# A change to a kernel

A Trainium2 kernel in raw Bass. Each change is traced through the code before it is run; then its result is given, and at the end why.

## The inputs

From the reference program:

~~~python
D_MODEL = 1024
BATCH = 1
SEQ = 1024
DEPTH = 1
DEC_BATCH = 8
DEC_SEQ = 8
PAST_LEN = 256
PAGE_SIZE = 128
POOL_WIDTH = D_MODEL // 4
SGU_WIDTH = D_MODEL // 4
ATT_WIDTH = D_MODEL // 2
MIX_WIDTH = POOL_WIDTH + SGU_WIDTH + ATT_WIDTH
POOL_WINDOWS = (2, 4, 8, 16)
POOL_GROUPS = len(POOL_WINDOWS)
POOL_GROUP_DIM = POOL_WIDTH // POOL_GROUPS
POOL_WMAX = max(POOL_WINDOWS)
POOL_BUF = POOL_WMAX - 1
SGU_GROUPS = 4
SGU_GROUP_DIM = SGU_WIDTH // SGU_GROUPS
SGU_CHUNK = 128
N_HEADS = 8
HEAD_DIM = ATT_WIDTH // N_HEADS
N_KV = 2
REP = N_HEADS // N_KV
N_BRANCH = 3
CMP_BLOCK = 32
CMP_HIDDEN = 2 * HEAD_DIM
SEL_BLOCK = 64
CMP_PER_SEL = SEL_BLOCK // CMP_BLOCK
N_SEL = 16
WINDOW = 512
Q_BLOCK = 128
FORCED_SCORE = 1e4
IN_WIDTH = POOL_WIDTH + 2 * SGU_WIDTH + ATT_WIDTH + N_BRANCH * 2 * N_KV * HEAD_DIM + N_HEADS * N_BRANCH
N_BUCKETS = 32
REL_MAX_DIST = 128
N_EXPERTS = 16
N_GROUPS = 4
EXPERTS_PER_GROUP = N_EXPERTS // N_GROUPS
TOP_K = 2
D_EXPERT = 512
LN_EPS = 1e-5
~~~

The reference program's inputs, by name, type and shape:

~~~text
x_prompt: float32 [1, 1024, 1024]
x_sample: float32 [8, 8, 1024]
cache_cmp_kv: float32 [1, 20, 128, 2, 2, 64]
cache_sel_kv: float32 [1, 20, 128, 2, 2, 64]
state_win_kv: float32 [1, 8, 256, 2, 2, 64]
state_pool: float32 [1, 8, 15, 256]
page_table: int32 [8, 2]
c_prompt: float32 [1, 1024]
c_sample: float32 [8, 1024]
w_in: float32 [1, 1024, 2072]
w_out: float32 [1, 1024, 1024]
pool_w: float32 [1, 4, 64, 64]
pool_scale: float32 [1, 256]
sgu_ln_g: float32 [1, 256]
sgu_ln_b: float32 [1, 256]
sgu_w: float32 [1, 4, 128, 128]
sgu_b: float32 [1, 4, 128]
cmp_pe: float32 [1, 2, 32, 64]
cmp_w1: float32 [1, 2, 2048, 128]
cmp_w2: float32 [1, 2, 128, 64]
rel_bias: float32 [32, 8]
w_mod: float32 [1, 1024, 6144]
b_mod: float32 [1, 6144]
ln_g: float32 [1, 2, 1024]
ln_b: float32 [1, 2, 1024]
router_w: float32 [1024, 16]
router_b: float32 [16]
moe_w_gate: float32 [1, 16, 1024, 512]
moe_w_up: float32 [1, 16, 1024, 512]
moe_w_down: float32 [1, 16, 512, 1024]
~~~

## The kernel

This version passes the check below. Parts that the changes do not touch are left out, as marked.

~~~python
import math
from contextlib import ExitStack
import numpy as np
import concourse.bass as bass
from concourse import mybir
F32, F32R, BF16, I32 = mybir.dt.float32, mybir.dt.float32r, mybir.dt.bfloat16, mybir.dt.int32
ALU, ACT, AX = mybir.AluOpType, mybir.ActivationFunctionType, mybir.AxisListType
P = 128
D = 1024
KT = D // P
SEQ, NB, JS = 1024, 8, 8
NS = NB * JS
NP_TILES = SEQ // P
NT = NP_TILES + 1
TOK = SEQ + NS
PAST, PAGE = 256, 128
NPAGE = PAST // PAGE
PW = 256
WINDOWS = (2, 4, 8, 16)
PBUF = 15
HD, NKV, REP, NH = 64, 2, 4, 8
KVW = 2 * NKV * HD
Q0 = 3 * PW
KV0 = Q0 + NH * HD
G0 = KV0 + 3 * KVW
IN_W = G0 + 3 * NH
CB, NC_P, NC_S = 32, SEQ // 32, PAST // 32
# ... lines 28 to 33 stand in the diff
NEG = -1e30
BIG = 1e30
MAX_SLOTS = (2 * TOK + NE * (MB - 1) + NE - 1) // MB
SCALE = HD ** -0.5
W_, MIX_ = 0, KT * IN_W
L_ = MIX_ + KT * TOK
QT_ = L_ + NH * D
KT_ = QT_ + 4 * TOK
VS_ = KT_ + 2 * TOK
KVR_ = VS_ + NT * 256
XH_ = KVR_ + 2 * 3 * KVW
S1_ = XH_ + 3 * D
CPH_ = S1_ + 2816
END_ = CPH_ + 2304
KEEP = 640
ZR_ = MIX_ + 4 * TOK
PART = KT * DE
# ... lines 51 to 59 left out
def constants():
    c = {}
    r = np.arange(P)
    ident = np.eye(P)
# ... lines 64 to 125 left out
def allocate(c, drop, *tensors):
    for _ in range(drop):
        c.stacks.pop().close()
    c.stacks.append(ExitStack())
    return [c.stacks[-1].enter_context(c.nc.sbuf_tensor(name, [P, n], kind)) for name, n, kind in tensors]
# ... lines 131 to 145 left out
def setup(nc, ctx, t):
# ... lines 147 to 149 left out
    c.psum = ctx.enter_context(nc.psum_tensor("psum", [P, 8 * 512], F32))
    c.sem = lambda name: ctx.enter_context(nc.semaphore(name))
    c.early = []
    def early_sem(name):
        c.early.append(nc.alloc_semaphore(name))
        return c.early[-1]
    c.early_sem = early_sem
    def view(off, *dims):
        n = 1
        for d in dims:
            n *= d
        assert off >= L_ or off + n <= L_
        a = c.low[:, off:off + n] if off < L_ else c.high[:, off - L_:off - L_ + n]
        names = "abcd"[:len(dims)]
        if len(dims) == 1:
            return a
        lhs = " ".join(names)
        return a.rearrange(f"p ({lhs}) -> p {lhs}", **{k: d for k, d in zip(names, dims)})
    c.view = view
    c.bank = lambda b, n=512: c.psum[:, b * 512:b * 512 + n]
    keep = c.keep
    c.ident = keep[:, 0:P]
# ... lines 172 to 174 left out
    c.page = ctx.enter_context(nc.sbuf_tensor("page", [1, NB * NPAGE], I32))
# ... lines 176 to 179 left out
    c.slot_e = ctx.enter_context(nc.sbuf_tensor("slot_e", [1, MAX_SLOTS], I32))
    c.start_e = ctx.enter_context(nc.sbuf_tensor("start_e", [1, NE + 1], I32))
# ... lines 182 to 188 stand in the diff
    c.w_in = view(W_, KT, IN_W)
    c.mix = view(MIX_, KT, TOK)
    c.bias = view(L_, NH, D)
# ... lines 192 to 204 stand in the diff
    c.x_in, c.out_done, c.cph_in, c.page_in = c.sem("x_in"), c.sem("out_done"), c.sem("cph_in"), c.sem("page_in")
    c.out_total = 0
    c.raw_in, c.lo_done, c.reloads = [c.sem(f"raw_in{p}") for p in range(3)], [c.sem(f"lo_done{p}") for p in range(3)], c.sem("reloads")
    o = 0
    c.pool_w = view(S1_, 4, HD); o += 4 * HD
    c.pool_sc = view(S1_ + o, 2); o += 2
    c.sgu_wT = view(S1_ + o, 4, P); o += 4 * P
    c.sgu_wS = view(S1_ + o, 4, NS); o += 4 * NS
    c.sgu_b = view(S1_ + o, 4); o += 4
    c.sgu_bS = view(S1_ + o, 4); o += 4
    c.lnv_g = view(S1_ + o, PW); o += PW
    c.lnv_b = view(S1_ + o, PW); o += PW
    c.vn = [view(S1_ + o + PW * s, PW) for s in range(2)]; o += 2 * PW
# ... lines 218 to 379 stand in the diff
    zuv = [c.view(ZR_ + 3 * PW + 2 * PW * s, 2, PW) for s in range(2)]
    kv = [c.view(KVR_ + 3 * KVW * s, 3, 2, P) for s in range(2)]
    dT = c.view(ZR_ + 3840, 4, P)
    first, same, prev = (c.cph1[:, 512 * n:512 * n + 512].rearrange("p (g t) -> p g t", g=4) for n in range(3))
# ... lines 384 to 394 left out
    c.bias_in = c.sem("bias_in")
    smp = NP_TILES
    n_kv_out = [0, 0]
# ... lines 398 to 415 stand in the diff
                sp.dma_start(t["o_win_s"][0, b, PAST - JS:PAST].rearrange("s a g d -> s (a g d)"),
                             kv[smp % 2][rows, 2, :, :].rearrange("p a d -> p (a d)")).then_inc(rows_out, 16)
                sp.dma_start(t["o_pool_s"][0, b, PBUF - JS:PBUF, :], zp[smp % 3][rows, :]).then_inc(rows_out, 16)
# ... lines 419 to 430 stand in the diff
                    c.out_total += 32
                pool.wait_ge(z_act, 3 * i + 3)
# ... lines 433 to 435 left out
                if i < smp:
                    outs = [("o_cmp_p", 0), ("o_sel_p", 1)] + ([("o_win_p", 2)] if i >= 4 else [])
                    for name, br in outs:
                        r0 = (i - 4 if br == 2 else i) * P
                        dst = t[name][0, 0, r0:r0 + P].rearrange("s a g d -> s (a g d)")
                        pool.dma_start(dst, kv[s][:, br, :, :].rearrange("p a d -> p (a d)")).then_inc(kv_out[s], 16)
                        n_kv_out[s] += 1
                else:
                    for name, br in (("o_cmp_s", 0), ("o_sel_s", 1)):
                        pool.dma_start(t[name][0].rearrange("b s a g d -> (b s) (a g d)"),
                                       kv[s][0:NS, br, :, :].rearrange("p a d -> p (a d)")).then_inc(kv_out[s], 16)
                        n_kv_out[s] += 1
                if i == smp - 1:
                    pool.dma_start(t["o_pool_p"][0, 0], zp[i % 3][P - PBUF:P, :]).then_inc(p_out, 16)
                if i == smp:
                    pool.wait_ge(vn_ready, NT)
# ... lines 452 to 463 stand in the diff
        total = [0, 0]
        for i in range(NT):
            total[i % 2] += (2 if i < 4 else 3) if i < smp else 2
# ... lines 467 to 472 stand in the diff
                if i >= 1:
                    pe.wait_ge(h_act, i)
# ... lines 475 to 479 left out
            def chunk(i, n):
                T = tile_rows(i)
                a, w = W_CHUNKS[n]
                if i == 0:
                    pe.wait_ge(c.w_in_in[n], 16)
# ... lines 485 to 494 left out
                for k in range(KT):
                    mm = pe.matmul(c.bank(2 + n % 2)[0:T, 0:w], hT[i % 2][:, k, 0:T], c.w_in[:, k, a:a + w],
                                   start=(k == 0), stop=(k == KT - 1))
                mm.then_inc(z_ready, 1)
# ... lines 499 to 524 stand in the diff
                    if i == 0:
# ... lines 526 to 551 left out
            def gating_out(i):
                T = tile_rows(i)
                pe.wait_ge(sgo_ready, i + 1)
# ... lines 555 to 560 stand in the diff
                if i + 1 < NT:
# ... lines 562 to 564 left out
                if i >= 1:
# ... lines 566 to 571 stand in the diff
                    chunk(i, 2)
# ... lines 573 to 584 left out
        def _(act):
            def h_part(i):
# ... lines 587 to 589 left out
                for k in range(4):
# ... lines 591 to 596 stand in the diff
                if i + 1 < smp:
# ... lines 598 to 601 left out
                    act.wait_ge(sgo_ready, i - 1)
# ... lines 603 to 608 stand in the diff
                    act.wait_ge(kT_ready, i - 1)
# ... lines 610 to 616 left out
        def _(dve):
# ... lines 618 to 622 left out
            def h_part(i):
# ... lines 624 to 632 left out
                for k in range(KT):
                    src = c.bank(k // 4)[:, (k % 4) * P:(k % 4) * P + NS].rearrange("p (b j) -> p b j", b=NB)
                    dst = hT[i % 2][:, k, 0:NS].rearrange("p (b j) -> p b j", b=NB)
                    scale = c.modT[:, KT + k, 1:9].unsqueeze(2).to_broadcast([P, NB, JS])
                    shift = c.modT[:, k, 1:9].unsqueeze(2).to_broadcast([P, NB, JS])
# ... lines 638 to 648 stand in the diff
                    dve.tensor_copy(c.kT[:, :, last * P:last * P + T],
                                    c.bank(7, 256).rearrange("p (b t) -> p b t", b=2)[:, :, 0:T]).then_inc(kT_evac, 1)
                if i < NT:
                    Ti = tile_rows(i)
                    dve.wait_ge(z_ready, 4 * i + 2)
                    dve.tensor_copy(zuv[i % 2][0:Ti, 1, :], c.bank(3)[0:Ti, 0:PW]).then_inc(z_dve, 1)
                if i >= 1:
                    dve.wait_ge(pd_ready, i)
                    if i >= 2:
                        dve.wait_ge(po_ready, i - 1)
# ... lines 659 to 664 stand in the diff
                    a.then_inc(po_evac, 1)
                    if i < NT and i % 2 == 0:
                        mod_vector(c, dve, i // 2 + 1)
                    bias = c.sgu_b if last < smp else c.sgu_bS
# ... lines 669 to 674 left out
                    dve.tensor_tensor(c.sgo[0:T, :], c.sgo[0:T, :], zuv[last % 2][0:T, 0, :], ALU.mult).then_inc(sgo_ready, 1)
# ... lines 676 to 678 left out
                if i < NT:
# ... lines 680 to 688 left out
                    dve.tensor_tensor(vn, vn, c.lnv_b[0:Ti, :], ALU.add).then_inc(vn_ready, 1)
# ... lines 690 to 695 left out
def block_compression(c):
    nc, t, sem = c.nc, c.t, c.early_sem
# ... lines 698 to 725 left out
    with nc.Block() as block:
        @block.sync
        def _(sp):
            sp.dma_start(pe_n[0:32, :], t["cmp_pe"][0].rearrange("s (c q) d -> (s c) (q d)", q=2)).then_inc(pe_in, 16)
            for n in range(tiles):
                if n >= 3:
                    sp.wait_ge(nt_ps, n - 2)
                dst = nat[n % 3]
                if n < 4:
                    src = t["o_cmp_p"][0, 0, n * 256:(n + 1) * 256].rearrange("(p q) s g d -> p q (s g) d", q=2)
                    for q in range(2):
                        sp.dma_start(dst[:, :, q, :], src[:, q]).then_inc(nat_in[n % 3], 16)
                else:
                    b = n - 4
                    for pg in range(NPAGE):
                        at = b * NPAGE + pg
                        page = sp.value_load(c.page[0:1, at:at + 1], min_val=0, max_val=t["cache_cmp_kv"].shape[1] - 1)
                        src = t["cache_cmp_kv"][0, bass.ds(page, 1)].rearrange("n (p q) s g d -> p q (n s g) d", q=2)
                        for q in range(2):
                            sp.dma_start(dst[64 * pg:64 * pg + 64, :, q, :], src[:, q]).then_inc(nat_in[n % 3], 16)
# ... lines 746 to 782 left out
        def _(act):
            for s in range(2):
                act.wait_ge(hid_ps, s + 1)
                act.activation(hid[:, s, :, :].rearrange("p g n -> p (g n)"), c.bank(2 + s)[:, 0:2 * nblk],
                               ACT.Gelu_apprx_tanh).then_inc(hid_ev, 1)
            act.activation(c.gates[:, 0:NP_TILES, :].rearrange("p a b -> p (a b)"),
                           c.gates[:, 0:NP_TILES, :].rearrange("p a b -> p (a b)"), ACT.Sigmoid).then_inc(c.gate_done, 1)
            act.activation(c.gates[0:NS, NP_TILES, :], c.gates[0:NS, NP_TILES, :], ACT.Sigmoid).then_inc(c.gate_done, 1)
# ... lines 791 to 817 left out
def block_decode_attention(c):
    nc, t, sem = c.nc, c.t, c.early_sem
# ... lines 820 to 823 left out
    WK = PAST + NS
# ... lines 825 to 832 left out
    pbuf = [c.view(o + WK * s, WK) for s in range(2)]; o += 2 * WK
# ... lines 834 to 843 left out
    with nc.Block() as block:
        @block.sync
        def _(sp):
            for at in range(NB * NPAGE):
                page = sp.value_load(c.page[0:1, at:at + 1], min_val=0, max_val=t["cache_sel_kv"].shape[1] - 1)
                sp.dma_start(nat_sel[:, at, :], t["cache_sel_kv"][0, bass.ds(page, 1)].rearrange("n s a g d -> s (n a g d)"))\
# ... lines 850 to 856 stand in the diff
                    pe.matmul(c.bank(6 + g)[:, 0:264], selr[0:JS, r, :], c.bias[0:JS, 4 * g + r, 640:904],
                              start=(r == 0), stop=(r == REP - 1))
                for r in range(REP):
                    mm = pe.matmul(c.bank(6 + g)[:, 272:280], selr[0:JS, r, :],
# ... lines 861 to 878 left out
            def scores(u):
# ... lines 880 to 888 left out
                if br == 0:
                    pe.matmul(c.bank(u % 2)[:, 0:NS], q, c.kcS[lo:lo + HD, NC_P:], start=True, stop=True).then_inc(s_ps, 1)
# ... lines 891 to 905 left out
            def values(u):
# ... lines 907 to 913 left out
                if br == 0:
                    pe.matmul(out, pT[u % 2][0:NS, 0, :], c.vcS[0:NS, g, :], start=True, stop=True).then_inc(o_ps, 1)
# ... lines 916 to 934 left out
            for g in range(2):
                for half in range(2):
                    pe.wait_ge(a2_ev, 1)
                    pe.transpose(c.bank(6 + g)[:, half * P:(half + 1) * P],
                                 acc2[:, g, half, :, :].rearrange("p a d -> p (a d)"), c.ident).then_inc(f_ps, 1)
        @block.scalar
        def _(act):
            for u, (br, g, half) in enumerate(units):
                w = NS if br == 0 else WK
                act.wait_ge(s_ev, u + 1)
                act.activation(pbuf[u % 2][:, 0:w], pbuf[u % 2][:, 0:w], ACT.Exp, bias=mx[:, u:u + 1], scale=-1.0,
                               accum_out=sm[:, u:u + 1]).then_inc(e_ev, 1)
        @block.vector
        def _(dve):
# ... lines 949 to 959 left out
            for g in range(2):
                dve.wait_ge(bs_ps, g + 1)
                for half in range(2):
                    dve.tensor_copy(bS[:, g, half, 0:PAST], c.bank(6 + g)[:, 0:PAST])
                    for dst, at in ((bS[:, g, half, PAST:], PAST), (bC[:, g, half, :], 272)):
                        dst = dst.rearrange("p (b j) -> p b j", b=NB)
                        src = c.bank(6 + g)[:, at:at + JS].unsqueeze(1).to_broadcast([P, NB, JS])
# ... lines 967 to 974 left out
            for n in range(8):
                dve.wait_ge(kt_ps, n + 1)
                dst = kTs[1 - n // 4][:, :, :].rearrange("p b s -> p (b s)")[:, (n % 4) * 512:(n % 4) * 512 + 512]
                dve.tensor_copy(dst, c.bank(2 + n % 2)).then_inc(kt_ev, 1)
            def soft(u):
# ... lines 980 to 984 left out
                bias = bC if br == 0 else bS
# ... lines 986 to 1022 left out
            for g in range(2):
                for half in range(2):
                    dve.wait_ge(f_ps, 2 * g + half + 1)
                for r in range(REP):
                    h = REP * g + r
                    lo = HD * (h % 2)
                    src = c.bank(6 + g)[lo:lo + HD, 0:256].rearrange("p (b r j) -> p b r j", b=NB, r=REP)[:, :, r, :]
# ... lines 1030 to 1035 left out
    nc, t, sem = c.nc, c.t, c.sem
# ... lines 1037 to 1075 left out
        def _(sp):
            sp.dma_start(c.w_out, t["w_out"][0].rearrange("(k p) n -> p k n", p=P)).then_inc(c.w_out_in, 16)
# ... lines 1078 to 1170 left out
        def _(pool):
            for i in range(NP_TILES):
                tile = slice(i * P, (i + 1) * P)
                for g in range(NKV):
                    own, other = slice(HD * g, HD * g + HD), slice(HD - HD * g, 2 * HD - HD * g)
                    pool.memset(kz[other, :, g, tile], 0.0).then_inc(kz_done, 1)
                    pool.tensor_copy(kz[own, :, g, tile], c.kT[own, :, tile]).then_inc(kz_done, 1)
# ... lines 1178 to 1277 left out
def row_broadcast(ap, offset, n, rows=P):
    return bass.AP(tensor=ap.tensor, offset=offset, ap=[[0, rows], [1, n]])
def sample_rows(c, v):
    return bass.AP(tensor=c.mod_d.tensor, offset=6 * D + v * D, ap=[[6 * D, NB], [0, JS], [1, D]])
def block_output(c):
    nc, t, sem = c.nc, c.t, c.sem
# ... lines 1284 to 1300 left out
        sem(n) for n in ("oo_ps", "oo_ev", "o_st", "o_sq", "o_nrm", "x1_a", "x1_ready", "h2_ready", "ot_ps", "ot_act",
                         "ot_dve", "r_ps", "r_ev", "o_link", "rs_done"))
# ... lines 1303 to 1403 left out
        def _(pool):
            pool.wait_ge(ln_in, 32)
            for i in range(NT):
                T = tile_rows(i)
                pool.wait_ge(nrm, i + 1)
                pool.tensor_tensor(x1[i % 2][0:T, :], x1[i % 2][0:T, :], lng[0:T, :], ALU.mult).then_inc(x1_a, 1)
                pool.wait_ge(x1_a, i + 1)
                pool.tensor_tensor(x1[i % 2][0:T, :], x1[i % 2][0:T, :], lnb[0:T, :], ALU.add).then_inc(x1_ready, 1)
            pool.wait_ge(x1_ready, NT)
# ... lines 1413 to 1484 left out
    nc, t, sem = c.nc, c.t, c.sem
# ... lines 1486 to 1493 left out
    strict, key16, key4, limits, before, slot_n, tok_id, place_n = (
        new(*d) for d in ((P,), (NE,), (4,), (8,), (NE, NE), (MAX_SLOTS + 1,), (NT,), (P,)))
# ... lines 1496 to 1506 left out
        sem(n) for n in ("sig_ready", "cnt_ready", "cnt_ps", "dest_ready", "ids_ps", "tab_ready", "r_link"))
    with nc.Block() as block:
        @block.sync
        def _(sp):
            sp.dma_start(consts, t["cph4"]).then_inc(c.cph_in, 16)
            load_expert(c, sp, 0)
        @block.scalar
        def _(act):
            act.activation(s, c.logits, ACT.Sigmoid).then_inc(sg, 1)
# ... lines 1516 to 1603 left out
        def _(pe):
            pe.wait_ge(cnt_ready, 1)
            flat = m.rearrange("p i e -> p (i e)")
            pe.matmul(c.bank(0)[:, 0:NT * NE], strict, flat, start=True, stop=True)
            pe.matmul(c.bank(1)[:, 0:NT * NE], ones, flat, start=True, stop=True).then_inc(cnt_ps, 1)
            pe.wait_ge(dest_ready, 1)
            for n in range(2 * NT):
                T = tile_rows(n // 2)
                mm = pe.matmul(c.bank(2)[:, 0:MAX_SLOTS + 1], one_place[0:T, n], one_slot[0:T, n], start=n == 0, stop=n == 2 * NT - 1)
            mm.then_inc(ids_ps, 1)
# ... lines 1614 to 1619 left out
        src = c.t[name][0, e].rearrange("(k p) f -> p k f", p=P) if isinstance(e, int) else \
            c.t[name][0, bass.ds(e, 1)].rearrange("a (k p) f -> p (a k) f", p=P)
        dst = c.raw[:, PART * p:PART * (p + 1)].rearrange("p (k f) -> p k f", k=nk)
        sp.dma_start(dst, src).then_inc(c.raw_in[p], 16)
def block_experts(c):
    nc, t, sem = c.nc, c.t, c.sem
# ... lines 1626 to 1631 left out
        sem(n) for n in ("xb_in", "x8_ps", "x8_hi", "x8_lo", "gate8_done", "up8_done", "down8_done", "silu8", "a_ready",
                         "a_ps", "a_hi", "a_lo", "y_act", "y_dve", "y_out", "id_set", "fetches", "fill_out", "filled"))
# ... lines 1634 to 1664 left out
    with nc.Block() as block:
        @block.sync
        def _(sp):
            with sp.Fori(1, NE) as e:
                load_expert(c, sp, e)
            with sp.Fori(0, slots(sp)):
                sp.sem_inc(fill_out, 16)
            with sp.Fori(slots(sp), MAX_SLOTS + 1) as n:
                sp.dma_start(c.y_d[bass.ds(n * MB + MB, MB), :].rearrange("p (a b) -> p a b", b=P),
                             c.ident.unsqueeze(1).to_broadcast([P, KT, P])).then_inc(fill_out, 16)
                sp.wait_ge(fill_out, n * 16 + 16)
                sp.sem_inc(filled, 1)
        @block.gpsimd
        def _(pool):
            def fetch(s, first):
                ins = pool.tensor_copy(c.id_now[:, :], c.ids_i[:, 0:1] if first else c.ids_i[:, bass.ds(s, 1)])
                ins.then_inc(id_set, 1)
                pool.wait_ge(id_set, s + 1)
                pool.sem_inc(fetches, 1)
                pool.indirect_dma_start(xb, None, c.h2_d, bass.IndirectOffsetOnAxis(ap=c.id_now[:, 0:1], axis=0)).then_inc(xb_in, 16)
            fetch(0, True)
            with pool.Fori(1, slots(pool) + 1) as s:
                pool.wait_ge(x_ps, s)
                fetch(s, False)
            pool.wait_ge(xb_in, slots(pool) * 16 + 16)
# ... lines 1690 to 1792 left out
        def _(dve):
            def split(p, e, odd, begun):
                for h in range(2):
                    dve.wait_ge(hi_done[p], e * 2 + 1 + h)
                    o, at = PART * p + h * PART // 2, place(p, odd) + h * PART // 2
# ... lines 1798 to 1832 left out
def block_combine(c):
    nc, t, sem = c.nc, c.t, c.sem
# ... lines 1835 to 1849 left out
        sem(n) for n in ("b9_done", "d9_done", "y9_sum", "g29_done", "a9_done", "s9_ready", "s9_sq", "s9_rs", "n9_done", "g9_done", "l9"))
    smp = NP_TILES
    with nc.Block() as block:
        @block.tensor
        def _(pe):
            for i in range(NT):
                T = tile_rows(i)
                pe.wait_ge(d_done, i + 1)
                pe.wait_ge(y_in[i % RY], 32 * (i // RY + 1))
                if i >= 4:
                    pe.wait_ge(g2_done, i - 3)
                for n in range(2):
                    for k in range(2):
                        mm = pe.matmul(c.bank(2 * (i % 4) + n)[0:T, :], diag[0:T, i, k, 0:T],
                                       yy[i % RY][k][0:T, 512 * n:512 * n + 512], start=(k == 0), stop=(k == 1))
                mm.then_inc(y_sum, 1)
        @block.gpsimd
        def _(pool):
# ... lines 1868 to 1876 left out
            for i in range(NT):
# ... lines 1878 to 1882 left out
                pool.tensor_tensor(out, out, lng2[0:T, :], ALU.mult).then_inc(g_done, 1)
# ... lines 1884 to 1886 left out
        def _(act):
            for i in range(NT):
                T = tile_rows(i)
                for k in range(2):
                    a = act.activation(diag[0:T, i, k, :], c.ident[0:T, :], ACT.Identity, scale=c.xw[0:T, i, k:k + 1])
                a.then_inc(d_done, 1)
            for i in range(NT):
                T = tile_rows(i)
                q = st[:, 24 * (i % 2):24 * (i % 2) + 24]
                act.wait_ge(st_ready, i + 1)
                act.activation(q[0:T, 16:17], q[0:T, 13:14], ACT.Sqrt).then_inc(sq, 1)
                act.wait_ge(rs_done, i + 1)
                if i >= 3:
                    act.wait_ge(done[i % 3], 16 * (i // 3))
                act.activation(nrm[i % 3][0:T, :], acc[i % 2][0:T, :], ACT.Identity, bias=q[0:T, 20:21],
                               scale=q[0:T, 16:17]).then_inc(n_done, 1)
        @block.vector
        def _(dve):
# ... lines 1905 to 1909 left out
            def residual(i):
# ... lines 1911 to 1915 left out
                dve.tensor_tensor(ac, c.psum[0:T, D * (i % 4):D * (i % 4) + D], (g2 if i < smp else g2s)[0:T, :],
                                  ALU.mult).then_inc(g2_done, 1)
# ... lines 1918 to 1929 left out
            def roots(i):
# ... lines 1931 to 1934 left out
                dve.scalar_tensor_tensor(out=q[:, 20:21], in0=q[:, 12:13], scalar=-1.0, in1=q[:, 16:17],
                                         op0=ALU.mult, op1=ALU.mult).then_inc(rs_done, 1)
# ... lines 1937 to 1953 left out
        def _(sp):
            for dst, src in ((g2, row_broadcast(c.mod_d, 5 * D, D)), (g2s[0:NS, :], sample_rows(c, 5)),
                             (lng2, row_broadcast(t["ln_g"], D, D)), (lnb2, row_broadcast(t["ln_b"], D, D))):
                sp.dma_start(dst, src).then_inc(v_in, 16)
            for i in range(NT):
                T = tile_rows(i)
                sp.dma_start(x1[0:T, i, :], c.x1_d[i * P:i * P + T, :]).then_inc(x1_in[i], 16)
            for i in range(NT):
                T = tile_rows(i)
                sp.wait_ge(b_done, i + 1)
                dst = t["o_y_p"][0, i * P:(i + 1) * P, :] if i < smp else t["o_y_s"].rearrange("b j d -> (b j) d")
                sp.dma_start(dst, nrm[i % 3][0:T, :]).then_inc(done[i % 3], 16)
# ... lines 1966 to 1972 stand in the diff
INPUTS = ("x_prompt", "x_sample", "cache_cmp_kv", "cache_sel_kv", "state_win_kv", "state_pool", "page_table",
          "c_prompt", "c_sample", "w_in", "w_out", "pool_w", "pool_scale", "sgu_ln_g", "sgu_ln_b", "sgu_w", "sgu_b",
          "cmp_pe", "cmp_w1", "cmp_w2", "rel_bias", "w_mod", "b_mod", "ln_g", "ln_b", "router_w", "router_b",
# ... lines 1976 to 2003 left out
~~~

## The check

Each version is built for the chip and then run in the instruction-level simulator with its race detector on. The run must end, and the outputs must be finite and agree with the reference within bounds. A version can fail by a data race, a semaphore race, a deadlock, NaN or inf, wrong values, a read of memory that it has not written, or a refusal by the build. The simulator fills memory that was never written with NaN and refuses most reads of bytes that still belong to an earlier tile.

## Change 1, to the kernel above

~~~diff
--- before.py
+++ after.py
@@ -28,6 +28,8 @@
 WIN_TILES = 4
 NBUCK = 32
 TABW = 1152
+TROWS = 16
+MQ = 256
 NE, DE, MB = 16, 512, 128
 ALPHA = 2.0 ** 0.25
 EPS = 1e-5
@@ -182,7 +184,7 @@
     c.stacks = []
     memory_mixer(c)
     c.mod_d = nc.dram_tensor("mod_d", (9, 6 * D), F32).ap()
-    c.tab_d = nc.dram_tensor("tab_d", (NH, P, TABW), F32).ap()
+    c.tab_d = nc.dram_tensor("tab_d", (NH, TROWS, TABW), F32).ap()
     c.h2_d = nc.dram_tensor("h2_d", (TOK, D), F32).ap()
     c.y_d = nc.dram_tensor("y_d", ((MAX_SLOTS + 2) * MB, D), F32).ap()
     c.x1_d = nc.dram_tensor("x1_d", (TOK, D), F32).ap()
@@ -192,13 +194,13 @@
     c.qT = view(QT_, 4, TOK)
     c.kT = view(KT_, 2, TOK)
     c.vs = view(VS_, NT, 2, 2, HD)
-    c.modw = [view(L_ + 4096 * s, 4, D) for s in range(2)]
-    c.mods = view(ZR_ + 1792, D)
-    c.modb = view(ZR_ + 1792 + D, D)
-    c.mods_1, c.modb_1 = view(XH_ + 2 * D, D), view(XH_ + D, D)
-    c.cT = view(S1_ + 2690, KT, 9)
+    c.modw = [view(L_, 4, D), view(L_ + 4096, 4, D), view(QT_, 4, D), view(KT_, 4, D)]
+    c.mods = view(ZR_ + 1792, MQ)
+    c.mods_1 = view(ZR_ + 3840, MQ)
+    c.cT = view(ZR_ + 1792 + MQ, KT, 32)
+    c.modb = view(ZR_ + 1792 + 2 * MQ, 6, MQ)
     c.modT = c.misc[:, 0:144].rearrange("p (a b) -> p a b", a=2 * KT)
-    c.modw_in = [c.sem(f"modw_in{s}") for s in range(2)]
+    c.modw_in = [c.sem(f"modw_in{s}") for s in range(4)]
     c.modb_in, c.mod_half_done = c.sem("modb_in"), c.sem("mod_half_done")
     c.mods_ready, c.mods_out = c.sem("mods_ready"), c.sem("mods_out")
     c.w_in_in = [c.sem(f"w_in_in{n}") for n in range(5)]
@@ -218,162 +220,63 @@
     c.sgo = view(S1_ + o, PW); o += PW
     c.pbuf = view(S1_ + o, PW); o += PW
     c.st = view(S1_ + o, 24); o += 24
-    assert o <= 2690 and 2690 + 72 <= 2816, o
+    assert o <= 2816, o
     return c
+def mod_place(n):
+    return n if n < 4 else n % 2
 def mod_load(c, sp, n):
     v, hh = n // 2, n % 2
-    if n >= 2:
-        sp.wait_ge(c.mod_half_done, n - 1)
+    if n >= 4:
+        sp.wait_ge(c.mod_half_done, n - 1 if n >= 6 else n - 3)
     src = c.t["w_mod"][0].rearrange("(k p) n -> p k n", p=P)[:, 4 * hh:4 * hh + 4, v * D:(v + 1) * D]
-    sp.dma_start(c.modw[n % 2], src).then_inc(c.modw_in[n % 2], 16)
+    sp.dma_start(c.modw[mod_place(n)], src).then_inc(c.modw_in[mod_place(n)], 16)
 def mod_products(c, pe, n):
     v, hh = n // 2, n % 2
-    pe.wait_ge(c.modw_in[n % 2], 16 * (n // 2 + 1))
-    if hh == 0 and v >= 1:
-        pe.wait_ge(c.mods_ready, v)
+    loads = n // 2 if n >= 4 else 1
+    pe.wait_ge(c.modw_in[mod_place(n)], 16 * loads)
+    if hh == 0 and v >= 2:
+        pe.wait_ge(c.mods_ready, v - 1)
     for k in range(4):
-        for m in range(2):
-            mm = pe.matmul(c.bank(4 + m)[0:9, :], c.cT[:, 4 * hh + k, :], c.modw[n % 2][:, k, m * 512:(m + 1) * 512],
+        for q in range(4):
+            mm = pe.matmul(c.bank(4 + v % 2)[32 * q:32 * q + 32, 0:MQ], c.cT[:, 4 * hh + k, :],
+                           c.modw[mod_place(n)][:, k, MQ * q:MQ * q + MQ],
                            start=(hh == 0 and k == 0), stop=(hh == 1 and k == 3))
     mm.then_inc(c.mod_half_done, 1)
 def mod_vector(c, dve, v):
     dve.wait_ge(c.mod_half_done, 2 * v + 2)
-    dve.wait_ge(c.modb_in, 16 * max(v + 1, 2))
+    if v == 0:
+        dve.wait_ge(c.modb_in, 16 * 4)
     if v >= 3:
-        dve.wait_ge(c.mods_out, 16 * (v - 2))
+        dve.wait_ge(c.mods_out, 64 * (v - 2))
     one = 0.0 if v in (0, 3) else 1.0
-    mods, modb = (c.mods_1, c.modb_1) if v == 1 else (c.mods, c.modb)
-    dve.scalar_tensor_tensor(out=mods[0:9, :], in0=c.psum[0:9, 2048:3072], scalar=one, in1=modb[0:9, :],
-                             op0=ALU.add, op1=ALU.add).then_inc(c.mods_ready, 1)
-def mod_bias_load(c, pool, v):
-    if v >= 2:
-        pool.wait_ge(c.mods_ready, v)
-    src = bass.AP(tensor=c.t["b_mod"].tensor, offset=v * D, ap=[[0, 9], [1, D]])
-    pool.dma_start((c.modb_1 if v == 1 else c.modb)[0:9, :], src).then_inc(c.modb_in, 16)
+    dve.scalar_tensor_tensor(out=c.mods_1 if v == 1 else c.mods, in0=c.bank(4 + v % 2)[:, 0:MQ], scalar=one,
+                             in1=c.modb[:, v, :], op0=ALU.add, op1=ALU.add).then_inc(c.mods_ready, 1)
+def mod_bias_load(c, pool):
+    for q in range(4):
+        src = bass.AP(tensor=c.t["b_mod"].tensor, offset=MQ * q, ap=[[0, 32], [D, 6], [1, MQ]])
+        pool.dma_start(c.modb[32 * q:32 * q + 32, :, :], src).then_inc(c.modb_in, 16)
 def mod_store(c, pool, v):
     pool.wait_ge(c.mods_ready, v + 1)
-    pool.dma_start(c.mod_d[:, v * D:(v + 1) * D], c.mods[0:9, :]).then_inc(c.mods_out, 16)
-W_CHUNKS = ((0, 512), (512, 256), (KV0, 512), (KV0 + 512, 280))
-def block_modulation(c):
+    for q in range(4):
+        pool.dma_start(c.mod_d[:, v * D + MQ * q:v * D + MQ * q + MQ], c.mods[32 * q:32 * q + 9, :]).then_inc(c.mods_out, 16)
+W_CHUNKS = ((0, 512), (512, 256), (KV0, 512), (KV0 + 512, 280), (Q0, 512))
+def block_projection(c):
     nc, t, sem = c.nc, c.t, c.early_sem
-    c_n = c.view(XH_, D)
-    onehot = c.view(QT_, TABW)
-    relb = c.view(QT_ + TABW, NH)
-    tab = c.tab = c.view(VS_ + 1152, TABW)
+    c_n = c.view(XH_ + 2 * D, D)
+    onehot = c.view(MIX_, TABW)
+    relb = c.view(MIX_ + TABW, NH)
+    tab = c.view(MIX_ + TABW + NH, TABW)
     sgu_n = c.view(KVR_, 4, P)
     sgb_n = c.view(KVR_ + 512, P)
-    c1 = c.view(CPH_, 2304)
-    trilT, blk64 = c1[:, 1536:1664], c1[:, 1664 + 512:1664 + 512 + 64]
-    rep8 = c1[:, 1664 + 576:1664 + 640]
-    c_in, ident_in, small_in = sem("c_in"), sem("ident_in"), sem("small_in")
-    silu_done, cT_ps, cT_done = sem("silu_done"), sem("cT_ps"), sem("cT_done")
+    c.cph1 = c.view(CPH_, 2304)
+    trilT, blk64 = c.cph1[:, 1536:1664], c.cph1[:, 1664 + 512:1664 + 512 + 64]
+    rep8 = c.cph1[:, 1664 + 576:1664 + 640]
+    c_in, ident_in, tab_in, sgu_in, cph1_in, small_in = (sem(n) for n in (
+        "c_in", "ident_in", "tab_in", "sgu_in", "cph1_in", "small_in"))
+    silu_done, cT_zero, cT_ps, cT_done = sem("silu_done"), sem("cT_zero"), sem("cT_ps"), sem("cT_done")
     tab_ps, tab_done, c.tab_out, neg_set = sem("tab_ps"), sem("tab_done"), sem("tab_out"), sem("neg_set")
     sgu_ps, sgu_done, sguS_ps, modT_ps, modT_done, sguS_done = (sem(n) for n in (
         "sgu_ps", "sgu_done", "sguS_ps", "modT_ps", "modT_done", "sguS_done"))
-    c.cph1 = c1
-    with nc.Block() as block:
-        @block.sync
-        def _(sp):
-            sp.dma_start(c_n[0:1, :], t["c_prompt"]).then_inc(c_in, 16)
-            sp.dma_start(c_n[1:9, :], t["c_sample"]).then_inc(c_in, 16)
-            sp.dma_start(c.ident, t["ident"]).then_inc(ident_in, 16)
-            mod_load(c, sp, 0)
-            mod_load(c, sp, 1)
-            for dst, src in (
-                (onehot[0:NBUCK + 1, :], t["onehot"]),
-                (relb[0:NBUCK, :], t["rel_bias"]),
-                (c1, t["cph1"]),
-                (sgu_n, t["sgu_w"][0].rearrange("g i j -> i g j")),
-                (sgb_n[0:4, :], t["sgu_b"][0]),
-                (c.pool_w[0:HD, :, :], t["pool_w"][0].rearrange("g c d -> c g d")),
-                (c.pool_sc, bass.AP(tensor=t["pool_scale"].tensor, offset=0, ap=[[1, P], [P, 2]])),
-                (c.lnv_g, bass.AP(tensor=t["sgu_ln_g"].tensor, offset=0, ap=[[0, P], [1, PW]])),
-                (c.lnv_b, bass.AP(tensor=t["sgu_ln_b"].tensor, offset=0, ap=[[0, P], [1, PW]])),
-                (c.pbuf[0:NB * PBUF, :], t["state_pool"][0].rearrange("b r w -> (b r) w")),
-                (c.page[0:1, :], t["page_table"].rearrange("(a b) q -> a (b q)", a=1)),
-            ):
-                sp.dma_start(dst, src, allow_slow_non_contiguous=dst is c.pool_sc).then_inc(small_in, 16)
-            sp.wait_ge(silu_done, 1)
-            sp.wait_ge(cT_ps, 1)
-            sp.dma_start(c.view(XH_, D)[:, :], t["x_prompt"][0, 0:P, :]).then_inc(c.x_in, 16)
-            mod_load(c, sp, 2)
-            mod_load(c, sp, 3)
-            src = t["w_in"][0].rearrange("(k p) n -> p k n", p=P)
-            for n, (a, w) in enumerate(W_CHUNKS):
-                sp.dma_start(c.w_in[:, :, a:a + w], src[:, :, a:a + w]).then_inc(c.w_in_in[n], 16)
-            for j in range(REP):
-                for g in range(NKV):
-                    to, at = Q0 + P * j + HD * g, Q0 + HD * (REP * g + j)
-                    sp.dma_start(c.w_in[:, :, to:to + HD], src[:, :, at:at + HD]).then_inc(c.w_in_in[4], 16)
-            sp.wait_ge(tab_done, 1)
-        @block.gpsimd
-        def _(pool):
-            mod_bias_load(c, pool, 0)
-            mod_bias_load(c, pool, 1)
-        @block.scalar
-        def _(act):
-            act.wait_ge(c_in, 32)
-            act.activation(c_n[0:9, :], c_n[0:9, :], ACT.Silu).then_inc(silu_done, 1)
-        @block.tensor
-        def _(pe):
-            pe.wait_ge(ident_in, 16)
-            pe.wait_ge(silu_done, 1)
-            for k in range(KT):
-                mm = pe.transpose(c.bank(7)[:, 9 * k:9 * k + 9], c_n[0:9, k * P:(k + 1) * P], c.ident[0:9, 0:9])
-            mm.then_inc(cT_ps, 1)
-            pe.wait_ge(cT_done, 1)
-            mod_products(c, pe, 0)
-            pe.wait_ge(small_in, 16 * 11)
-            pe.wait_ge(neg_set, 1)
-            for n in range(3):
-                w = TABW // 3
-                mm = pe.matmul(c.bank(n)[0:NH, 0:w], relb[0:NBUCK + 1, :], onehot[0:NBUCK + 1, n * w:(n + 1) * w],
-                               start=True, stop=True)
-            mm.then_inc(tab_ps, 1)
-            for g in range(4):
-                pe.transpose(c.bank(3)[:, g * P:(g + 1) * P], sgu_n[:, g, :], c.ident)
-            pe.transpose(c.bank(6)[:, 200:204], sgb_n[0:4, :], c.ident[0:4, 0:4]).then_inc(sgu_ps, 1)
-            mod_products(c, pe, 1)
-            pe.wait_ge(sgu_done, 2)
-            for g in range(4):
-                pe.matmul(c.bank(7)[0:NS, g * NS:(g + 1) * NS], rep8[0:JS, :],
-                          c.sgu_wT[0:JS, g, 0:JS].unsqueeze(1).to_broadcast([JS, NB, JS]), start=True, stop=True)
-            pe.matmul(c.bank(7)[0:NS, 256:260], rep8[0:JS, :], c.sgu_b[0:JS, :], start=True, stop=True).then_inc(sguS_ps, 1)
-            mod_products(c, pe, 2)
-            mod_products(c, pe, 3)
-            for v in range(2):
-                pe.wait_ge(c.mods_ready, v + 1)
-                for k in range(KT):
-                    o = (v * KT + k) * 9
-                    mm = pe.transpose(c.bank(6)[:, o:o + 9], (c.mods, c.mods_1)[v][0:9, k * P:(k + 1) * P], c.ident[0:9, 0:9])
-                mm.then_inc(modT_ps, 1)
-        @block.vector
-        def _(dve):
-            dve.memset(relb[NBUCK:NBUCK + 1, :], NEG).then_inc(neg_set, 1)
-            dve.wait_ge(cT_ps, 1)
-            dve.tensor_copy(c.cT, c.bank(7, 72).rearrange("p (k a) -> p k a", k=KT)).then_inc(cT_done, 1)
-            dve.wait_ge(tab_ps, 1)
-            w = TABW // 3
-            dve.tensor_copy(tab[0:NH, :].rearrange("p (a b) -> p a b", a=3),
-                            c.psum[0:NH, 0:1536].rearrange("p (a b) -> p a b", a=3)[:, :, 0:w]).then_inc(tab_done, 1)
-            dve.wait_ge(sgu_ps, 1)
-            dve.tensor_tensor(c.sgu_wT, c.bank(3).rearrange("p (g i) -> p g i", g=4),
-                              trilT.unsqueeze(1).to_broadcast([P, 4, P]), ALU.mult).then_inc(sgu_done, 1)
-            dve.tensor_copy(c.sgu_b, c.bank(6)[:, 200:204]).then_inc(sgu_done, 1)
-            dve.wait_ge(sguS_ps, 1)
-            dve.tensor_tensor(c.sgu_wS[0:NS, :, :], c.bank(7)[0:NS, 0:256].rearrange("p (g i) -> p g i", g=4),
-                              blk64[0:NS, :].unsqueeze(1).to_broadcast([NS, 4, NS]), ALU.mult).then_inc(sguS_done, 1)
-            dve.tensor_copy(c.sgu_bS[0:NS, :], c.bank(7)[0:NS, 256:260]).then_inc(sguS_done, 1)
-            mod_vector(c, dve, 0)
-            dve.wait_ge(modT_ps, 1)
-            dve.tensor_copy(c.modT[:, 0:KT, :], c.bank(6)[:, 0:72].rearrange("p (a b) -> p a b", a=KT)).then_inc(modT_done, 1)
-            mod_vector(c, dve, 1)
-            dve.wait_ge(modT_ps, 2)
-            dve.tensor_copy(c.modT[:, KT:, :], c.bank(6)[:, 72:144].rearrange("p (a b) -> p a b", a=KT)).then_inc(modT_done, 1)
-            dve.wait_ge(modT_done, 2)
-            dve.wait_ge(sguS_done, 2)
-def block_projection(c):
-    nc, t, sem = c.nc, c.t, c.early_sem
     x = c.view(XH_, D)
     hT = [c.view(XH_ + D * (1 + s), KT, P) for s in range(2)]
     zp = [c.view(ZR_ + PW * s, PW) for s in range(3)]
@@ -398,18 +301,50 @@
     with nc.Block() as block:
         @block.sync
         def _(sp):
+            sp.dma_start(c_n[0:1, :], t["c_prompt"]).then_inc(c_in, 16)
+            sp.dma_start(c_n[1:9, :], t["c_sample"]).then_inc(c_in, 16)
+            sp.dma_start(c.ident, t["ident"]).then_inc(ident_in, 16)
+            for n in range(4):
+                mod_load(c, sp, n)
+            sp.dma_start(x, t["x_prompt"][0, 0:P, :]).then_inc(c.x_in, 16)
+            w_src = t["w_in"][0].rearrange("(k p) n -> p k n", p=P)
+            def load_w(n):
+                a, w = W_CHUNKS[n]
+                sp.dma_start(c.w_in[:, :, a:a + w], w_src[:, :, a:a + w]).then_inc(c.w_in_in[n], 16)
+            load_w(0)
+            load_w(1)
+            sp.dma_start(onehot[0:NBUCK + 1, :], t["onehot"]).then_inc(tab_in, 16)
+            sp.dma_start(relb[0:NBUCK, :], t["rel_bias"]).then_inc(tab_in, 16)
+            sp.dma_start(sgu_n, t["sgu_w"][0].rearrange("g i j -> i g j")).then_inc(sgu_in, 16)
+            sp.dma_start(sgb_n[0:4, :], t["sgu_b"][0]).then_inc(sgu_in, 16)
+            sp.dma_start(c.cph1, t["cph1"]).then_inc(cph1_in, 16)
+            load_w(2)
+            load_w(3)
+            for dst, src in (
+                (c.pool_w[0:HD, :, :], t["pool_w"][0].rearrange("g c d -> c g d")),
+                (c.pool_sc, bass.AP(tensor=t["pool_scale"].tensor, offset=0, ap=[[1, P], [P, 2]])),
+                (c.lnv_g, bass.AP(tensor=t["sgu_ln_g"].tensor, offset=0, ap=[[0, P], [1, PW]])),
+                (c.lnv_b, bass.AP(tensor=t["sgu_ln_b"].tensor, offset=0, ap=[[0, P], [1, PW]])),
+                (c.pbuf[0:NB * PBUF, :], t["state_pool"][0].rearrange("b r w -> (b r) w")),
+                (c.page[0:1, :], t["page_table"].rearrange("(a b) q -> a (b q)", a=1)),
+            ):
+                sp.dma_start(dst, src, allow_slow_non_contiguous=dst is c.pool_sc).then_inc(small_in, 16)
+            load_w(4)
             for i in range(1, NT):
                 sp.wait_ge(xT_ready, i)
                 T = tile_rows(i)
                 src = t["x_prompt"][0, i * P:(i + 1) * P, :] if i < smp else t["x_sample"].rearrange("b j d -> (b j) d")
                 sp.dma_start(x[0:T, :], src).then_inc(c.x_in, 16)
+                if i == 1:
+                    sp.wait_ge(tab_done, 1)
+                    sp.dma_start(c.tab_d, tab[0:NH, :].unsqueeze(1).to_broadcast([NH, TROWS, TABW])).then_inc(c.tab_out, 16)
                 if i + 3 <= 11:
                     mod_load(c, sp, i + 3)
-                if i == 1:
-                    sp.dma_start(c.tab_d, c.tab[0:NH, :].unsqueeze(1).to_broadcast([NH, P, TABW])).then_inc(c.tab_out, 16)
             sp.wait_ge(c.mod_half_done, 12)
-            src = bass.AP(tensor=c.tab_d.tensor, offset=P - 1, ap=[[TABW - 1, P], [P * TABW, NH], [1, D]])
-            sp.dma_start(c.bias, src).then_inc(c.bias_in, 16)
+            sp.wait_ge(c.tab_out, 16)
+            for a in range(P // TROWS):
+                src = bass.AP(tensor=c.tab_d.tensor, offset=P - 1 - TROWS * a, ap=[[TABW - 1, TROWS], [TROWS * TABW, NH], [1, D]])
+                sp.dma_start(c.bias[TROWS * a:TROWS * a + TROWS], src).then_inc(c.bias_in, 16)
             sp.wait_ge(z_act, 3 * NT)
             for b in range(NB):
                 rows = slice(JS * b, JS * b + JS)
@@ -419,12 +354,11 @@
             sp.wait_ge(rows_out, 32 * NB)
         @block.gpsimd
         def _(pool):
-            mod_bias_load(c, pool, 2)
+            mod_bias_load(c, pool)
             vec = 2
             for i in range(NT):
                 T, s = tile_rows(i), i % 2
                 if i == 4:
-                    pool.wait_ge(c.tab_out, 16)
                     pool.dma_start(t["o_pool_s"][0, :, 0:PBUF - JS, :], t["state_pool"][0, :, JS:PBUF, :]).then_inc(c.out_done, 16)
                     pool.dma_start(t["o_win_s"][0, :, 0:PAST - JS].rearrange("b s a g d -> b (s a g d)"),
                                    t["state_win_kv"][0, :, JS:PAST].rearrange("b s a g d -> b (s a g d)")).then_inc(c.out_done, 16)
@@ -452,12 +386,10 @@
                     pool.dma_start(t["o_sgu_s"][0].rearrange("b j w -> (b j) w"), c.vn[i % 2][0:NS, :]).then_inc(sgv_out, 16)
                 if i >= 2 and i % 2 == 0:
                     mod_store(c, pool, vec)
-                    if vec < 5:
-                        mod_bias_load(c, pool, vec + 1)
                     vec += 1
             pool.wait_ge(p_out, 16)
             pool.wait_ge(sgv_out, 16)
-            pool.wait_ge(c.mods_out, 16 * 4)
+            pool.wait_ge(c.mods_out, 64 * 4)
             for s in range(2):
                 pool.wait_ge(kv_out[s], 16 * n_kv_out[s])
         kv_dmas = {}
@@ -467,6 +399,40 @@
             kv_dmas[i] = 16 * total[i % 2]
         @block.tensor
         def _(pe):
+            def silu_turn():
+                pe.wait_ge(ident_in, 16)
+                pe.wait_ge(silu_done, 1)
+                for k in range(KT):
+                    mm = pe.transpose(c.bank(7)[:, 9 * k:9 * k + 9], c_n[0:9, k * P:(k + 1) * P], c.ident[0:9, 0:9])
+                mm.then_inc(cT_ps, 1)
+                pe.wait_ge(cT_done, 1)
+            def modulation_turn(v):
+                pe.wait_ge(c.mods_ready, v + 1)
+                for m in range(2):
+                    at = (2 * v + m) * P
+                    mm = pe.transpose(c.bank(6)[:, at:at + P], (c.mods, c.mods_1)[v][:, m * P:(m + 1) * P], c.ident)
+                mm.then_inc(modT_ps, 1)
+            def bias_table():
+                pe.wait_ge(tab_in, 32)
+                pe.wait_ge(neg_set, 1)
+                w = TABW // 3
+                for n, b in enumerate((4, 5, 6)):
+                    if b == 6:
+                        pe.wait_ge(modT_done, 2)
+                    mm = pe.matmul(c.bank(b)[0:NH, 0:w], relb[0:NBUCK + 1, :], onehot[0:NBUCK + 1, n * w:(n + 1) * w],
+                                   start=True, stop=True)
+                mm.then_inc(tab_ps, 1)
+            def gate_weights():
+                pe.wait_ge(sgu_in, 32)
+                for g in range(4):
+                    pe.transpose(c.bank(7)[:, g * P:(g + 1) * P], sgu_n[:, g, :], c.ident)
+                pe.transpose(c.bank(6)[:, 400:404], sgb_n[0:4, :], c.ident[0:4, 0:4]).then_inc(sgu_ps, 1)
+            def sample_gate_weights():
+                pe.wait_ge(sgu_done, 2)
+                for g in range(4):
+                    pe.matmul(c.bank(7)[0:NS, g * NS:(g + 1) * NS], rep8[0:JS, :],
+                              c.sgu_wT[0:JS, g, 0:JS].unsqueeze(1).to_broadcast([JS, NB, JS]), start=True, stop=True)
+                pe.matmul(c.bank(7)[0:NS, 256:260], rep8[0:JS, :], c.sgu_b[0:JS, :], start=True, stop=True).then_inc(sguS_ps, 1)
             def transposes(i):
                 T = tile_rows(i)
                 pe.wait_ge(c.x_in, 16 * (i + 1))
@@ -499,26 +465,34 @@
             def queries(i):
                 T = tile_rows(i)
                 if i == 0:
-                    pe.wait_ge(c.w_in_in[4], 16 * 2 * REP)
+                    pe.wait_ge(c.w_in_in[4], 16)
+                    pe.wait_ge(tab_done, 1)
+                    pe.wait_ge(sgu_done, 2)
                 else:
                     pe.wait_ge(q_evac, i)
                 for j in range(REP):
                     for k in range(KT):
-                        two = c.w_in[:, k, Q0 + P * j:Q0 + P * j + P]
-                        mm = pe.matmul(c.bank(6)[:, j * P:j * P + T], two, hT[i % 2][:, k, 0:T],
-                                       start=(k == 0), stop=(k == KT - 1))
+                        for g in range(NKV):
+                            at = Q0 + HD * (REP * g + j)
+                            mm = pe.matmul(c.bank(6)[HD * g:HD * g + HD, j * P:j * P + T], c.w_in[:, k, at:at + HD],
+                                           hT[i % 2][:, k, 0:T], start=(k == 0), stop=(k == KT - 1))
                 mm.then_inc(q_done, 1)
             def keys(i):
                 T = tile_rows(i)
                 pe.wait_ge(z_act, 3 * i + 3)
                 if i >= 1:
                     pe.wait_ge(so_evac, i)
+                else:
+                    pe.wait_ge(sguS_done, 2)
                 for br in range(2):
                     mm = pe.transpose(c.bank(7)[:, br * P:br * P + T], kv[i % 2][0:T, 1 + br, 0, :], c.ident[0:T, 0:T])
                 mm.then_inc(kT_ready, 1)
             def pool_window(i):
                 T = tile_rows(i)
                 pe.wait_ge(kT_evac, i + 1)
+                if i == 0:
+                    pe.wait_ge(cph1_in, 16)
+                    pe.wait_ge(small_in, 16 * 6)
                 for g in range(4):
                     out = c.bank(7)[0:HD, g * P:g * P + T]
                     cols = slice(g * HD, (g + 1) * HD)
@@ -555,6 +529,11 @@
                 for m in range(2):
                     mm = pe.transpose(c.bank(7)[:, m * P:m * P + T], c.sgo[0:T, m * P:(m + 1) * P], c.ident[0:T, 0:T])
                 mm.then_inc(so_ready, 1)
+            silu_turn()
+            for n in range(4):
+                mod_products(c, pe, n)
+            for v in range(2):
+                modulation_turn(v)
             transposes(0)
             for i in range(NT + 1):
                 last = i - 1
@@ -566,6 +545,10 @@
                     keys(last)
                 if i < NT:
                     chunk(i, 1)
+                if i == 0:
+                    bias_table()
+                    gate_weights()
+                    sample_gate_weights()
                 if i >= 1:
                     pool_window(last)
                 if i < NT:
@@ -591,6 +574,9 @@
                     a = act.activation(hT[i % 2][:, k, :], c.bank(0)[:, k * P:(k + 1) * P], ACT.Identity,
                                        bias=c.modT[:, k, 0:1], scale=c.modT[:, KT + k, 0:1])
                 a.then_inc(h_act, 1)
+            act.wait_ge(c_in, 32)
+            act.activation(c_n[0:9, :], c_n[0:9, :], ACT.Silu).then_inc(silu_done, 1)
+            act.wait_ge(modT_done, 2)
             h_part(0)
             for i in range(NT):
                 T, s = tile_rows(i), i % 2
@@ -603,6 +589,8 @@
                 act.copy(zp[i % 3][0:T, :], c.bank(2)[0:T, 0:PW])
                 act.copy(zuv[s][0:T, 0, :], c.bank(2)[0:T, PW:2 * PW]).then_inc(z_act, 1)
                 act.wait_ge(z_ready, 4 * i + 3)
+                if i == 0:
+                    act.wait_ge(sgu_ps, 1)
                 if i >= 2:
                     act.wait_ge(kv_out[s], kv_dmas[i - 2])
                     act.wait_ge(v_copied, i - 1)
@@ -638,11 +626,40 @@
                     linked(dve.tensor_tensor(dst, src, scale, ALU.mult))
                     a = dve.tensor_tensor(dst, dst, shift, ALU.add)
                 a.then_inc(h_dve, 1)
+            def table_and_gate_weights():
+                dve.wait_ge(tab_ps, 1)
+                dve.wait_ge(sgu_ps, 1)
+                w = TABW // 3
+                for n, b in enumerate((4, 5, 6)):
+                    a = dve.tensor_copy(tab[0:NH, n * w:(n + 1) * w], c.bank(b)[0:NH, 0:w])
+                a.then_inc(tab_done, 1)
+                dve.wait_ge(cph1_in, 16)
+                dve.tensor_tensor(c.sgu_wT, c.bank(7).rearrange("p (g i) -> p g i", g=4),
+                                  trilT.unsqueeze(1).to_broadcast([P, 4, P]), ALU.mult).then_inc(sgu_done, 1)
+                dve.tensor_copy(c.sgu_b, c.bank(6)[:, 400:404]).then_inc(sgu_done, 1)
+                dve.wait_ge(sguS_ps, 1)
+                dve.tensor_tensor(c.sgu_wS[0:NS, :, :], c.bank(7)[0:NS, 0:256].rearrange("p (g i) -> p g i", g=4),
+                                  blk64[0:NS, :].unsqueeze(1).to_broadcast([NS, 4, NS]), ALU.mult).then_inc(sguS_done, 1)
+                dve.tensor_copy(c.sgu_bS[0:NS, :], c.bank(7)[0:NS, 256:260]).then_inc(sguS_done, 1)
+            dve.memset(relb[NBUCK:NBUCK + 1, :], NEG).then_inc(neg_set, 1)
+            dve.memset(c.cT, 0.0).then_inc(cT_zero, 1)
+            dve.wait_ge(cT_zero, 1)
+            dve.wait_ge(cT_ps, 1)
+            dve.tensor_copy(c.cT[:, :, 0:9], c.bank(7, 72).rearrange("p (k a) -> p k a", k=KT)).then_inc(cT_done, 1)
+            for v in range(2):
+                mod_vector(c, dve, v)
+                dve.wait_ge(modT_ps, v + 1)
+                src = c.bank(6)[:, 256 * v:256 * v + 256].rearrange("p (m q r) -> p q m r", m=2, q=4)[:, :, :, 0:9]
+                dst = c.modT[:, KT * v:KT * v + KT, :].rearrange("p (q m) r -> p q m r", m=2)
+                dve.tensor_copy(dst, src).then_inc(modT_done, 1)
+            dve.wait_ge(modT_done, 2)
             h_part(0)
             for i in range(NT + 1):
                 last = i - 1
                 if i + 1 < NT:
                     h_part(i + 1)
+                if i == 0:
+                    table_and_gate_weights()
                 if i >= 1:
                     T = tile_rows(last)
                     dve.wait_ge(kT_ready, i)
@@ -659,6 +676,8 @@
                     dve.tensor_copy(dT[0:HD, :, 0:T], c.bank(7)[0:HD, :].rearrange("p (g t) -> p g t", g=4)[:, :, 0:T])\
                         .then_inc(pd_evac, 1)
                     dve.wait_ge(po_ready, i)
+                    if i == 1:
+                        dve.wait_ge(c.tab_out, 16)
                     for m in range(2):
                         a = dve.tensor_scalar(c.mix[:, m, last * P:last * P + T], c.bank(7)[:, m * P:m * P + T],
                                               c.pool_sc[:, m:m + 1], None, ALU.mult)
@@ -850,7 +869,7 @@
                     .then_inc(nats_in, 16)
         @block.tensor
         def _(pe):
-            pe.wait_ge(c.bias_in, 16)
+            pe.wait_ge(c.bias_in, 16 * (P // TROWS))
             pe.wait_ge(c.cph_in, 32)
             for g in range(2):
                 for r in range(REP):
@@ -1966,7 +1985,7 @@
             sp.wait_ge(c.out_done, c.out_total)
             for s in range(3):
                 sp.wait_ge(done[s], 16 * ((NT - s + 2) // 3))
-BLOCKS = (block_modulation, block_projection, block_compression, block_decode_attention,
+BLOCKS = (block_projection, block_compression, block_decode_attention,
           retire_early_semaphores, block_prompt_attention, memory_output, block_output, memory_routing, block_routing,
           memory_experts, block_experts, memory_combine, block_combine)
 CONST_INPUTS = ("ident", "onehot", "cph1", "cph2", "cph3", "cph4")
~~~

### Trace

1. Hunks in order.
- Constants `TROWS = 16`, `MQ = 256` are added.
- `tab_d` shrinks to (NH, 16, TABW).
- `modw` gets four places; `mods` shrinks, and `mods_1`, `cT` (32 columns) and `modb` (6 vectors) move; `modw_in` becomes 4 semaphores.
- The mod helpers use banks 4 and 5 by `v % 2`, in four 32-partition quadrants.
- `block_modulation` is removed and its work goes into `block_projection`. `small_in` now counts 6 loads; `tab_in`, `sgu_in`, `cph1_in` and `cT_zero` are new.
- SP's load order, the table store and the eight-part bias load change; the Pool stores change.
- PE gets new prologue functions, split `queries`, and waits in `keys` and `pool_window`. Act gets a prologue and a `sgu_ps` wait. DVE gets a prologue, `table_and_gate_weights` and a `tab_out` wait.
- The `bias_in` count changes, and so does `BLOCKS`.

2. Addresses relative to L_: QT 8192, KT 12544, VS 14720, KVR 17024, XH 18560. `modw[2]` is 8192..12288 and `modw[3]` is 12544..16640, so it stays below KVR. Relative to ZR_: `zuv` ends at 1792, `mods` is 1792..2048, `cT` 2048..2304, `modb` 2304..3840, `mods_1` 3840..4096. In `block_projection` only `dT` shares bytes with `mods_1`. Its first write is at DVE's i=1, after `dve.wait_ge(modT_ps, v + 1)` for v=1. Disjoint or ordered.

3. Load places: n=4 waits `mod_half_done` 1, n=5 waits 2, n=6 waits 5, n=11 waits 10. Each is the product that last read the place. Products: n=4 wants `modw_in[0]` at 32 (loads 0, 4), and n=10 wants 80 (0, 4, 6, 8, 10). The counts agree.

4. Does a `start` flag in one quadrant disturb another group? The four q groups write partitions 32q..32q+31 of one bank. The Trainium skill's PSUM page says the bits are cleared per bank × written quadrant, so interleaved groups in different quadrants stand. In `queries`, g=0 and g=1 use quadrants 0-1 and 2-3 likewise, and successive j finish before the next starts. Columns `Q0 + HD*(REP*g+j)` land at partitions HD*g, matching the old permuted weights.

5. Bank reuse across v: v=2 writes bank 4 after `mods_ready` 1, v=3 writes bank 5 after 2, v=4 needs 3. The `tab` matmuls also use 4, 5 and 6. PE passes `pe.wait_ge(tab_done, 1)` in `queries(0)`, which guards bank 6 there. The product calls for n≥4 are in omitted lines, so their exact place against it is not judged.

6. Modulation transposes: partition 32q+r, column 128m+x becomes column 32q+r of block m. `"p (m q r) -> p q m r"` feeds k=2q+m, which is right. Turn 1 writes bank 6 after `mods_ready` 2, which DVE raises after its copy of turn 0. Rows 9..31 of each quadrant come from zeroed `cT` plus bias, and so are finite.

7. Bias: part a reads from `127-16a + r*(TABW-1) + x`, which is row r, column 127-p+x with p=16a+r. Columns run 0..1150, below 1152. The wait of 16*8=128 matches eight loads. `sp.wait_ge(c.tab_out, 16)` orders DRAM, and `mod_half_done` 12 frees L_.

8. Can DVE's `tab_out` wait hang? SP at i=1 issues the x load first, then waits `tab_done`. DVE raises that at i=0 after `h_part(1)`, `tab_ps` and `sgu_ps`; PE raises those after chunk(0,1). `sample_gate_weights` waits `sgu_done` 2, which comes from DVE before its `sguS_ps` wait. No cycle shows.

9. Overlays: `tab` occupies MIX_+1160..2312. The first `mix` write for m=0,1 follows `dve.wait_ge(c.tab_out, 16)`. Those for the gating rows follow `sgo_ready`, raised later on DVE. `sgu_n` and `sgb_n` under `kv[0]` are guarded by `act.wait_ge(sgu_ps, 1)`. `c_n` under `hT[1]` was read by PE before its transposes(1). `mods_out` counts 64 per vector, and the end asks for 256. Sound.

10. The removed block carried `pe.wait_ge(small_in, 16 * 11)` and a block end, so every small load had landed before projection. Now six loads are counted: `pool_w`, `pool_sc`, `lnv_g`, `lnv_b`, `pbuf`, `page`. Who waits for them? Only `pe.wait_ge(small_in, 16 * 6)` inside `pool_window`, for i == 0. The new `small_in` was not a name in the old projection block, so the unchanged omitted lines cannot wait on it.

11. Who reads `lnv_g` and `lnv_b`? DVE, in its loop under `if i < NT:`, ending in `dve.tensor_tensor(vn, vn, c.lnv_b[0:Ti, :], ALU.add).then_inc(vn_ready, 1)`. The first trip is i=0. PE calls `pool_window(last)` only at its i=1, and it first needs `kT_evac` 1. DVE raises that in its own i=1, after the i=0 normalisation. So PE's wait comes behind the DVE read and cannot guard it.

12. Is there another path at i=0? DVE waits on `xT`-type semaphores in `h_part(1)`, `tab_ps`, `sgu_ps`, `cph1_in`, `sguS_ps` and `z_ready`. Behind those stand `x_in`, `tab_in`, `sgu_in`, `cph1_in` and `w_in_in`, never `small_in`. The x load of tile 1 is issued on SP after the `lnv` loads, and DVE depends on it. The DMA page says completion is not FIFO per issuing engine, and that placing two DMAs on one queue does not order them. The DMA writes of `lnv_g` and `lnv_b` are therefore unordered with DVE's reads.

13. Other small tensors: `pool_w` is read after the wait, and `pool_sc` after `po_ready`, behind that PE wait. `pbuf` serves the last tile, later still. `trilT`, `blk64` and `rep8` follow `cph1_in`, directly or through `sgu_done`. Only the `lnv` pair is exposed.

14. Weighing: addresses, banks, counts and layouts hold where printed. The unguarded read at DVE's i=0 exists on every schedule, though the data may usually have landed by then. That makes a detector report likelier than NaN or wrong values. The forecast is a data race on `lnv_g`/`lnv_b`. The remaining doubt is whether the detector credits same-queue DMA order through the tile-1 x load.

Verdict before the run: it fails with a data race (chance of passing: 13 in 100).

### Result

The version passed the check. It also gave the right result on a Trainium2 chip.

## Why change 1 passed

A near version failed with a data race:

~~~text
PsumBankConflict: PSUM bank conflict (core 0): DVE READ(psum) and the earlier PE WRITE(psum) both use PSUM bank 6, partitions 0-31, and nothing orders them: the earlier instruction is PE instruction #116 and engine DVE is only synchronized with PE instructions through #111.
Prior Instruction I-361 :  PE Matmult out=[dt.float32@psum_set+3472:[[4096, 128], [1, 4]]] in=[dt.float32@keep_set:[[640, 4], [1, 4]], dt.float32@high_set+17536:[[26752, 4], [1, 128]]] start_tensor_calc=True stop_tensor_calc=True is_transpose=True tile_size=(32, 128) tile_position=(0, 0)  update:S[sgu_ps]++1
[cut]
~~~

From that version to this one:

~~~diff
--- before.py
+++ after.py
@@ -629,9 +629,9 @@
             def table_and_gate_weights():
                 dve.wait_ge(tab_ps, 1)
+                dve.wait_ge(sgu_ps, 1)
                 w = TABW // 3
                 for n, b in enumerate((4, 5, 6)):
                     a = dve.tensor_copy(tab[0:NH, n * w:(n + 1) * w], c.bank(b)[0:NH, 0:w])
                 a.then_inc(tab_done, 1)
-                dve.wait_ge(sgu_ps, 1)
                 dve.wait_ge(cph1_in, 16)
                 dve.tensor_tensor(c.sgu_wT, c.bank(7).rearrange("p (g i) -> p g i", g=4),
~~~

The easiest place to break is PSUM bank 6 in the new prologue. `bias_table` fills banks 4, 5 and 6 and raises `tab_ps`. PE then runs `gate_weights`, whose last transpose writes `c.bank(6)[:, 400:404]` and raises `sgu_ps`. DVE copies `c.bank(b)[0:NH, 0:w]` from the same bank; the columns differ, but the partitions share quadrant 0-31.

In the near version DVE waited only for `tab_ps` before those copies. The message names PE instruction #116 writing at element 3472, which is 6*512+400, with DVE synchronized only through #111. The gap of five is the four `sgu_n` transposes plus the `sgb_n` one.

Here `dve.wait_ge(sgu_ps, 1)` stands before the copies. Afterwards `queries(0)` waits for `tab_done` 1 and `sgu_done` 2 before PE writes bank 6 again. The deciding rule, in both the message and the Trainium skill's PSUM page, is that two engines' accesses conflict by bank and quadrant, not by address.

The trace in hindsight. The forecast was wrong. Step 12 failed: "The DMA writes of `lnv_g` and `lnv_b` are therefore unordered with DVE's reads." It stopped at the warning that completion is not FIFO, without counting engines. The Trainium skill's DMA page also says each engine's semaphore increment lands only after every earlier write from that engine. Both `lnv` loads and the tile-1 `x` load span 128 partitions, likely all k = 16 on SP's row, with `x` issued later. `pe.wait_ge(c.x_in, 16 * (i + 1))` asks for 32 at tile 1, so all 16 engines have posted, behind their `lnv` writes. DVE's `h_part(1)` depends on that tile before the first normalisation. How the race detector credits this is not shown. Steps 13 and 14 inherit the error.

Step 5 discussed bank 6 but never set the copies against the `sgb_n` transpose; step 8 used `sgu_ps` only for deadlock.

To carry over. When blocks merge and small PSUM results share a bank, check each read against every write to that bank and quadrant, not just its own producer. When a load's own wait goes, count whether a later awaited DMA on the same queue covers all the same engines before calling it unordered.
